# A change to a kernel

A Trainium2 kernel in raw Bass. Each change is traced through the code before it is run; then its result is given, and at the end why.

## The inputs

From the reference program:

~~~python
D_MODEL = 1024
BATCH = 1
SEQ = 2048
DEPTH = 1
CHUNK = 64
CONV_WIDTH = 3
D_CONV = D_MODEL
CONV_GROUPS = 16
HEAD_DIM = 64
N_Q_HEADS = 16
N_KV_HEADS = 2
GQA_GROUP = N_Q_HEADS // N_KV_HEADS
D_ATTN = N_Q_HEADS * HEAD_DIM
D_KV = N_KV_HEADS * HEAD_DIM
WINDOW = 128
WINDOW_CHUNKS = WINDOW // CHUNK
RMS_EPS = 1e-6
NEG_INF = -1e30
SPLIT_SIZES = (D_CONV, D_CONV, D_CONV, D_CONV,
               D_ATTN, D_KV, D_KV, D_ATTN,
               D_MODEL, D_MODEL)
SPLIT_POINTS = tuple(int(v) for v in np.cumsum(SPLIT_SIZES)[:-1])
D_IN_PROJ = int(sum(SPLIT_SIZES))
kernel_name = "hybrid_shortconv_swa_sink_gated_merge"
_drawn_inputs = setup_inputs
def setup_inputs(seed: int = 0) -> dict:
    key = jax.random.key(seed)
    ks = jax.random.split(key, 10)
    x = jax.random.normal(ks[0], (BATCH, SEQ, D_MODEL), jnp.float32)
    norm_pre = 1.0 + 0.05 * jax.random.normal(ks[1], (DEPTH, D_MODEL), jnp.float32)
    w_in = jax.random.normal(ks[2], (DEPTH, D_MODEL, D_IN_PROJ), jnp.float32) * D_MODEL ** -0.5
    conv_w = jax.random.normal(ks[3], (DEPTH, CONV_WIDTH, D_CONV), jnp.float32) * CONV_WIDTH ** -0.5
    sinks = 0.5 * jax.random.normal(ks[4], (DEPTH, N_Q_HEADS), jnp.float32)
    w_proj_a = jax.random.normal(ks[5], (DEPTH, D_CONV, D_MODEL), jnp.float32) * D_CONV ** -0.5
    w_proj_b = jax.random.normal(ks[6], (DEPTH, D_ATTN, D_MODEL), jnp.float32) * D_ATTN ** -0.5
    w_out = jax.random.normal(ks[7], (DEPTH, D_MODEL, D_MODEL), jnp.float32) * D_MODEL ** -0.5
    norm_post = 1.0 + 0.05 * jax.random.normal(ks[8], (DEPTH, D_MODEL), jnp.float32)
    return {"x": x, "norm_pre": norm_pre, "w_in": w_in, "conv_w": conv_w, "sinks": sinks,
            "w_proj_a": w_proj_a, "w_proj_b": w_proj_b, "w_out": w_out, "norm_post": norm_post}
def setup_inputs(seed=0):
    import zlib
    import numpy as np
    out = dict(_drawn_inputs(seed))
    spreads = {}
    factors = {'sinks': 8.0}
    for name, (base, spread) in spreads.items():
        noise = np.random.default_rng([zlib.crc32(name.encode()), seed]).standard_normal(out[name].shape)
        drawn = base * np.exp(spread * noise) if base else spread * noise
        out[name] = __import__('jax').numpy.asarray(drawn.astype(out[name].dtype))
    for name, factor in factors.items():
        out[name] = (out[name] * factor).astype(out[name].dtype)
    return out
~~~

## The kernel

This version passes the check below. Parts that the changes do not touch are left out, as marked.

~~~python
import concourse.bass as bass
from concourse import mybir
from contextlib import ExitStack
def hybrid_trunk(nc, x, norm_pre, w_in, conv_w, sinks, w_proj_a, w_proj_b, w_out, norm_post, out):
    f32, f32r = mybir.dt.float32, mybir.dt.float32r
    ACT, ALU, AX = mybir.ActivationFunctionType, mybir.AluOpType, mybir.AxisListType
    P = 128
    _, S, D = x.shape
    KT = D // P
    TB = 512
    NB = S // TB
    NT = TB // P
    CHUNK, HD = 64, 64
    NC = TB // CHUNK
    UNIT = 4
    NU = NC // UNIT
    NH = sinks.shape[1]
    NPAIR = NH // 2
# ... lines 19 to 24 stand in the diff
    C_XA, C_B, C_C, C_ZA, C_Q = 0, D, 2 * D, 3 * D, 4 * D
    C_K = 5 * D
    C_V = C_K + DKV
    C_ZB = C_V + DKV
# ... lines 29 to 32 left out
    J_KV = J_CA + 2 * KT
    J_AT = J_KV + 2
    J_CB = J_AT + 2 * NPAIR
    J_FIN = J_CB + 2 * KT
    NJ = J_FIN + KT
    U_CONV, U_CA, U_KV = 0, KT, 2 * KT
    U_AT = U_KV + 1
    U_CB = U_AT + NPAIR
    U_FIN = U_CB + KT
    NU01 = U_FIN + KT // 2
    win = w_in[0].rearrange("(t p) n -> p t n", p=P)
# ... lines 44 to 48 left out
    with ExitStack() as ctx:
        def sb(name, shape, dt=f32):
            return ctx.enter_context(nc.sbuf_tensor(name, shape, dt))
        def sem(name):
            return ctx.enter_context(nc.semaphore(name))
        h_hi, h_lo = sb("h_hi", [P, KT, TB], f32r), sb("h_lo", [P, KT, TB], f32r)
        u_hi, u_lo = sb("u_hi", [P, KT, TB], f32r), sb("u_lo", [P, KT, TB], f32r)
        m_hi, m_lo = sb("m_hi", [P, KT, TB], f32r), sb("m_lo", [P, KT, TB], f32r)
# ... lines 57 to 59 left out
        xn = m_a[:, :, :].rearrange("p k n -> p (k n)").rearrange("p (t d) -> p t d", t=NT)
        xa_s, th_c, sg_c, v_s, t_a, t_b, uf_c = (m_a[:, n, :] for n in range(7))
        w_raw = sb("w_raw", [P, 2, KT, P])
        w_hi, w_lo = sb("w_hi", [P, 2, KT, P], f32r), sb("w_lo", [P, 2, KT, P], f32r)
        work = sb("work", [P, KT, TB])
        y = work[:, :, :].rearrange("p k n -> p (k n)").rearrange("p (t d) -> p t d", t=NT)
        th, sg, u_f, p_s = ([work[:, 2 * n + k, :] for k in range(2)] for n in range(4))
# ... lines 67 to 73 stand in the diff
        xt = sb("xt", [P, 4, D])
        ident = sb("ident", [P, P])
        gpost = sb("gpost", [P, D])
        gpre = sb("gpre", [P, KT])
        taps = sb("taps", [P, CW, KT])
        sink = sb("sink", [P, NPAIR])
        nsink = sb("nsink", [P, NPAIR])
# ... lines 81 to 84 left out
        esink = sb("esink", [P, NU, UNIT])
        den = sb("den", [P, NU, UNIT])
        rden = sb("rden", [P, NU, UNIT])
# ... lines 88 to 94 stand in the diff
        bank = ctx.enter_context(nc.psum_tensor("bank", [P, 8, TB], f32))
        VAL, TR, SC = 2, 4, 6
        raw_loaded = [sem(f"raw_loaded{n}") for n in range(2)]
        whi_ready, wlo_ready = sem("whi_ready"), sem("wlo_ready")
        job_done = sem("job_done")
        drained = [sem(f"drained{n}") for n in range(3)]
        consts_loaded, consts_made = sem("consts_loaded"), sem("consts_made")
        pool_set, ident_ready = sem("pool_set"), sem("ident_ready")
        x_loaded = [sem(f"x_loaded{n}") for n in range(NT)]
        res_loaded = [sem(f"res_loaded{n}") for n in range(NT)]
        stored = [sem(f"stored{n}") for n in range(NT)]
        xsq_done, xms_done, xrs_ready, xn_ready = map(sem, ("xsq_done", "xms_done", "xrs_ready", "xn_ready"))
        xT_done, hhi_ready, hlo_ready = map(sem, ("xT_done", "hhi_ready", "hlo_ready"))
        tap2_done, tap1_done, tap0_done = map(sem, ("tap2_done", "tap1_done", "tap0_done"))
        tanh_ready, gate_ready, bgate_ready = map(sem, ("tanh_ready", "gate_ready", "bgate_ready"))
# ... lines 110 to 116 stand in the diff
        den_ready, rden_ready, probs_ready = map(sem, ("den_ready", "rden_ready", "probs_ready"))
        pT_done, pthi_ready, ptlo_ready, pv_done = map(sem, ("pT_done", "pthi_ready", "ptlo_ready", "pv_done"))
# ... lines 119 to 124 stand in the diff
        def column(tensor, k):
            return tensor[:, columns(k, 1)]
        def column2(tensor, n, k):
# ... lines 128 to 130 left out
        def f(ap):
            return ap.bitcast(f32)
# ... lines 133 to 138 left out
        def _(sp):
            def load(slot, parts):
                for dst, src in parts:
                    sp.dma_start(dst, src).then_inc(raw_loaded[slot], 16)
            def cols(slot, src, at):
                h = KT // 2
                return [(w_raw[:, slot, k * h:(k + 1) * h, :], src[:, k * h:(k + 1) * h, bass.ds(at, P)])
                        for k in (1, 0)]
            def head_cols(slot, base, j):
                return [(w_raw[:, slot, :, g * HD:(g + 1) * HD],
                         win[:, :, bass.ds(j * HD + base + g * NPAIR * HD, HD)]) for g in range(2)]
            def head_rows(slot, at):
                return [(w_raw[g * HD:(g + 1) * HD, slot, :, :], wpb[g][:, :, bass.ds(at, P)])
                        for g in (1, 0)]
            def rows(tiles, b, t):
                return tiles[b * NT + t] if isinstance(b, int) else tiles[bass.ds(b * NT + t, 1)].squeeze(0)
            def column(at):
                return at if isinstance(at, int) else sp.snap(at)
            def slot_free(b, j):
                sp.wait_ge(wlo_ready, b * NJ + j - 1)
# ... lines 159 to 161 left out
            def residual(b, t):
                sp.dma_start(xt[:, t, :], rows(x_tiles, b, t)).then_inc(res_loaded[t], 16)
            def conv(b, i, s0, s1, first=False):
                for s in range(s0, s1):
                    at = column(i * P + (C_XA, C_C, C_ZA, C_B)[s])
                    if not first:
# ... lines 168 to 174 stand in the diff
            def body(b, last):
                with sp.Fori(0, KT) as i:
                    for s, (src, c) in enumerate(((win, C_GA), (wpa, 0))):
                        at = column(i * P + c)
                        slot_free(b, i * 2 + J_CA + s)
                        load(s, cols(s, src, at))
# ... lines 181 to 201 stand in the diff
                        slot_free(b, i * 2 + J_FIN + s)
                        load(s, cols(s, wo, at))
                for t in range(NT):
                    if not last:
                        sp.wait_ge(xn_ready, b * NT + NT + t + 1)
                    residual(b, t)
                if not last:
                    conv(b + 1, 0, 0, 4)
# ... lines 210 to 216 stand in the diff
                        sp.wait_ge(stored[t], b * 16 + 16)
                else:
                    all_stored = sp.snap(b * 16 + 16)
                    slot_free(b + 1, 4 * (KT - 1))
                    for t in range(NT):
                        sp.wait_ge(stored[t], all_stored)
                    load(0, cols(0, win, (KT - 1) * P + C_XA))
                    conv(b + 1, KT - 1, 1, 4)
# ... lines 225 to 231 stand in the diff
                elif bk == 2:
                    pe.wait_ge(drained[2], b * KT + use + 1)
                else:
                    pe.wait_ge(uf_ready, b * 2 * KT + use + 1)
# ... lines 236 to 241 stand in the diff
                mm.then_inc(job_done, 1)
            def norm_transposes(b, i, at=SC):
                for s in range(2):
# ... lines 245 to 248 left out
            def out_transposes(b, i, s):
                pe.wait_ge(drained[s], b * NU01 + i + U_FIN + 2)
                if not (isinstance(i, int) and i == 0):
                    pe.wait_ge(rows_ready[s], b * (KT // 2) + i)
                for t in range(NT):
                    mm = nc.tensor.transpose(bank[:, TR + s, t * P:(t + 1) * P],
                                             o_s[:, s, t * P:(t + 1) * P], ident[:, :])
                mm.then_inc(oT_done, 1)
            def probs_transposes(b, j, after_values):
                for u in range(NU):
                    if after_values:
                        if u == 0:
                            pe.wait_ge(uf_ready, b * 2 * KT + j + KT + 1)
                    else:
                        pe.wait_ge(ptlo_ready, (b * NPAIR + j - 1) * NU + u + 1)
                    pe.wait_ge(probs_ready, (b * NPAIR + j) * NU + u + 1)
                    for c in range(UNIT):
# ... lines 266 to 280 stand in the diff
                pe.wait_ge(uf_ready, b * 2 * KT + i * 2 + KT + 1)
                for n in range(NC):
                    u, c = n // UNIT, n % UNIT
                    for m, (v, pt) in enumerate(((v_hi, pt_hi), (v_hi, pt_lo), (v_lo, pt_hi))):
                        mm = nc.tensor.matmul(bank[:, VAL + n // 2, n % 2 * 2 * P:(n % 2 + 1) * 2 * P], v[:, n, :],
# ... lines 286 to 291 stand in the diff
                    pe.wait_ge(hlo_ready, 2 * i - 2)
                norm_transposes(0, i, at=TR + i % 2 * 2)
            def body(b, last):
                for s in range(4):
                    job(b, s, s % 2, s, U_CONV, h_hi, h_lo,
                        ready=(lambda k: pe.wait_ge(hlo_ready, b * KT + k + 1)) if s == 0 else None)
# ... lines 298 to 300 left out
                with pe.Fori(0, KT) as i:
                    job(b, i * 2 + J_CA, 0, 0, i + U_CA, h_hi, h_lo)
                    pe.wait_ge(ulo_ready, b * 2 * KT + KT)
                    job(b, i * 2 + J_CA + 1, 1, 1, i + U_CA, u_hi, u_lo)
                job(b, J_KV, 0, 0, U_KV, h_hi, h_lo)
# ... lines 306 to 313 stand in the diff
                    for c in range(UNIT):
                        k0 = (u * UNIT + c) * CHUNK
                        mm = nc.tensor.transpose(bank[:, SC + u, c * P:(c + 1) * P], v_t[:, k0:k0 + 2 * CHUNK], ident[:, :])
# ... lines 317 to 361 stand in the diff
                    with pe.Fori(1, KT // 2) as i:
                        final(i)
# ... lines 364 to 369 stand in the diff
            def split_hi(b, j, slot, ahead=2):
                n = j + ahead
                act.wait_ge(raw_loaded[slot], b * (NJ * 16) + (n - slot) * 16 + 32)
# ... lines 373 to 385 stand in the diff
                    nc.scalar.activation(tile(h_hi, i * 2 + s), bank[:, at + s, :], ACT.Copy,
                                         scale=column(gpre, i * 2 + s)).then_inc(hhi_ready, 1)
            def probs_hi(b, j, par):
# ... lines 389 to 394 left out
            def exps(b, j, jcol):
                for u in range(NU):
                    act.wait_ge(negm_ready, (b * NPAIR + j) * NU + u + 1)
                    for c in range(UNIT):
                        nc.scalar.activation(p_s[u][:, c * P:(c + 1) * P], bank[:, SC + u, c * P:(c + 1) * P], ACT.Exp,
# ... lines 400 to 419 stand in the diff
                    split_hi(b, j, 0)
                    act.wait_ge(drained[1], b * NU01 + i + 1)
                    nc.scalar.activation(xa_s, bank[:, 0, :], ACT.Copy).then_inc(drained[0], 1)
# ... lines 423 to 428 left out
                with act.Fori(0, KT) as i:
                    j = i * 2 + J_CA
                    split_hi(b, j, 0)
                    act.wait_ge(res_added, b * NT + 1)
                    act.wait_ge(drained[1], b * NU01 + i + U_CA + 1)
# ... lines 434 to 453 stand in the diff
                def u_highs(i):
                    for k in range(2):
# ... lines 456 to 486 left out
                def merge(i, first=False):
                    j = i * 4 + J_CB
                    split_hi(b, j, 0)
                    act.wait_ge(drained[1], b * NU01 + i * 2 + U_CB + 1)
                    nc.scalar.activation(th[0], bank[:, 0, :], ACT.Tanh, scale=0.5).then_inc(drained[0], 1)
                    if first:
                        probs_hi(b, NPAIR - 1, 1)
                    split_hi(b, j + 1, 1)
                    nc.scalar.activation(th[1], bank[:, 1, :], ACT.Tanh, scale=0.5).then_inc(drained[1], 1)
                    if first:
                        u_highs(NPAIR // 2 - 1)
                    split_hi(b, j + 2, 0)
                    m_high(i, 0)
# ... lines 500 to 509 stand in the diff
                        split_hi(b, j, 0)
                    act.wait_ge(job_done, b * NJ + j + 1)
# ... lines 512 to 534 stand in the diff
            V = nc.vector
            def split_lo(b, j, slot, ahead=2):
                n = j + ahead
# ... lines 538 to 545 stand in the diff
                    dve.wait_ge(hhi_ready, b * KT + i * 2 + s + 1)
                    k = i * 2 + s
                    V.scalar_tensor_tensor(tile(h_lo, k), bank[:, at + s, :], column(gpre, k),
                                           f(tile(h_hi, k)), ALU.mult, ALU.subtract).then_inc(hlo_ready, 1)
            def u_low(b, n, k, uf):
                dve.wait_ge(uhi_ready, b * 2 * KT + n + 1)
# ... lines 552 to 570 stand in the diff
                    j = i * 4
                    n = b * KT + i
                    split_lo(b, j, 0)
# ... lines 574 to 599 left out
                with dve.Fori(0, KT) as i:
                    j = i * 2 + J_CA
                    split_lo(b, j, 0)
                    dve.wait_ge(drained[0], b * NU01 + i + U_CA + 2)
# ... lines 604 to 622 stand in the diff
                    dve.wait_ge(scores_done, n + 1)
                    V.tensor_scalar(bank[:, SC, 0:CHUNK], bank[:, SC, 0:CHUNK], mask0[:, :], None,
                                    ALU.add).then_inc(masked, 1)
                    dve.wait_ge(masked, b * NPAIR + j + 1)
# ... lines 627 to 652 left out
                def attended(i):
                    dve.wait_ge(pv_done, b * (NPAIR // 2) + i + 1)
                    dve.wait_ge(ulo_ready, b * 2 * KT + i * 2 + KT)
                    dve.wait_ge(drained[1], b * NU01 + i * 2 + U_AT + 3)
                    for k in range(2):
                        for g in range(2):
                            r = slice(g * HD, (g + 1) * HD)
# ... lines 660 to 666 stand in the diff
                    for k in range(2):
                        u_low(b, i * 2 + (KT + k), i * 2 + k, u_f[k])
                split_lo(b, J_AT, 0)
# ... lines 670 to 713 left out
                def merge(i, first=False):
                    j = i * 4 + J_CB
                    split_lo(b, j, 0)
                    if first:
                        probs_lo(NPAIR - 1, 1)
                    split_lo(b, j + 1, 1)
                    if first:
                        attended(NPAIR // 2 - 1)
                        u_lows(NPAIR // 2 - 1)
                    merge_tile(i, 0)
                    split_lo(b, j + 2, 0)
                    m_low(i, 0)
                    merge_tile(i, 1)
                    m_low(i, 1)
                    split_lo(b, j + 3, 1)
                merge(0, first=True)
                with dve.Fori(1, KT // 2) as i:
# ... lines 731 to 740 stand in the diff
                    V.tensor_copy(o_s[:, 1, :], bank[:, 1, :]).then_inc(drained[1], 1)
                    if split:
# ... lines 743 to 763 stand in the diff
            G = nc.gpsimd
            G.memset(ident[:, :], 0.0).then_inc(pool_set, 1)
            G.memset(mhalf[:, :], -0.5).then_inc(pool_set, 1)
            G.memset(inv_d[:, :], 1.0 / D).then_inc(pool_set, 1)
# ... lines 768 to 772 left out
            def rstd(ss, ms, rs, want, sums, done, ready):
                pool.wait_ge(sums, want)
                G.tensor_tensor(ms, ss, inv_d[:, 0:ss.shape[1]], ALU.mult).then_inc(ready[0], 1)
                pool.wait_ge(ready[0], done * 2 + 1)
                G.tensor_tensor(ms, ms, eps[:, 0:ss.shape[1]], ALU.add).then_inc(ready[0], 1)
# ... lines 778 to 800 stand in the diff
    import numpy as np
    import concourse.bacc as bacc
# ... lines 803 to 809 left out
    shape = arrays["x_dram"].shape
# ... lines 811 to 814 left out
~~~

## The check

Each version is built for the chip and then run in the instruction-level simulator with its race detector on. The run must end, and the outputs must be finite and agree with the reference within bounds. A version can fail by a data race, a semaphore race, a deadlock, NaN or inf, wrong values, a read of memory that it has not written, or a refusal by the build. The simulator fills memory that was never written with NaN and refuses most reads of bytes that still belong to an earlier tile.

## Change 1, to the kernel above

~~~diff
--- before.py
+++ after.py
@@ -19,6 +19,7 @@
     CW = conv_w.shape[1]
     DKV = (w_in.shape[2] - 8 * D) // 2
     SCALE = HD ** -0.5
+    WARM = 72
     EPS = 1e-6
     NEG = -1e30
     assert DKV == P and CW == 3 and NPAIR * HD * 2 == D
@@ -67,7 +68,7 @@
         o_s = sb("o_s", [P, 2, TB])
         cx = sb("cx", [P, CW - 1 + TB])
         cx_tail = sb("cx_tail", [P, KT, CW - 1])
-        k_hi, k_lo = sb("k_hi", [P, CHUNK + TB], f32r), sb("k_lo", [P, CHUNK + TB], f32r)
+        keys = sb("keys", [P, 2, CHUNK + TB], f32r)
         v_t = sb("v_t", [P, CHUNK + TB])
         v_hi, v_lo = sb("v_hi", [P, NC, P], f32r), sb("v_lo", [P, NC, P], f32r)
         q_hi, q_lo = sb("q_hi", [P, NC, P], f32r), sb("q_lo", [P, NC, P], f32r)
@@ -88,7 +89,7 @@
         ssx = sb("ssx", [P, NT])
         msx = sb("msx", [P, NT])
         rsx = sb("rsx", [P, NT])
-        sso = sb("sso", [P, NT])
+        sso, sso_end = sb("sso", [P, NT]), sb("sso_end", [P, NT])
         mso = sb("mso", [P, NT])
         rso = sb("rso", [P, NT])
         mhalf, inv_d, eps = sb("mhalf", [P, NT]), sb("inv_d", [P, NT]), sb("eps", [P, NT])
@@ -110,7 +111,7 @@
         uf_ready, uhi_ready, ulo_ready = map(sem, ("uf_ready", "uhi_ready", "ulo_ready"))
         kvhead_ready, khi_ready, vT_done, vhi_ready, vlo_ready = map(
             sem, ("kvhead_ready", "khi_ready", "vT_done", "vhi_ready", "vlo_ready"))
-        tails_moved, klo_tail_moved = sem("tails_moved"), sem("klo_tail_moved")
+        tails_moved = sem("tails_moved")
         qhi_ready = sem("qhi_ready")
         scores_done, masked, max_ready, negm_ready, exp_done = map(
             sem, ("scores_done", "masked", "max_ready", "negm_ready", "exp_done"))
@@ -119,6 +120,7 @@
         mf_ready, msum_ready, mhi_ready, mlo_ready = map(sem, ("mf_ready", "msum_ready", "mhi_ready", "mlo_ready"))
         oT_done, osq_done, oms_done, ors_ready, y_ready, res_added = map(
             sem, ("oT_done", "osq_done", "oms_done", "ors_ready", "y_ready", "res_added"))
+        last_scaled, last_added = sem("last_scaled"), sem("last_added")
         rows_ready = [sem(f"rows_ready{n}") for n in range(2)]
         def columns(at, n):
             return slice(at, at + n) if isinstance(at, int) else bass.ds(at, n)
@@ -168,7 +170,18 @@
                         slot_free(b, i * 4 + s)
                     load(s % 2, cols(s % 2, win, at))
             x_rows(0)
-            conv(0, 0, 0, 2, first=True)
+            conv(0, 0, 0, 1, first=True)
+            with nc.allow_non_contiguous_dma(reason="small constants, once"):
+                sp.dma_start(gpre[:, :], norm_pre[0].rearrange("(t p) -> p t", p=P)).then_inc(consts_loaded, 16)
+                for w in range(CW):
+                    sp.dma_start(taps[:, w, :], conv_w[0, w].rearrange("(t p) -> p t", p=P)).then_inc(consts_loaded, 16)
+                for a in range(2):
+                    for g in range(2):
+                        sp.dma_start(sink[a * HD:(a + 1) * HD, :].rearrange("p (i g) -> p i g", g=2)[:, :, g],
+                                     sinks.rearrange("o (g i a) -> g a o i", g=2, a=2)[g, a].to_broadcast(
+                                         [HD, NPAIR // 2])).then_inc(consts_loaded, 16)
+            sp.dma_start(gpost[:, :], norm_post[0:1, :].to_broadcast([P, D])).then_inc(consts_loaded, 16)
+            conv(0, 0, 1, 2, first=True)
             conv(0, 0, 2, 4)
             with sp.Fori(1, KT) as i:
                 conv(0, i, 0, 4)
@@ -181,21 +194,24 @@
                 for s, c in enumerate((C_K, C_V)):
                     slot_free(b, J_KV + s)
                     load(s, cols(s, win, c))
-                with sp.Fori(0, NPAIR) as j:
-                    for s, c in enumerate((C_Q, C_ZB)):
-                        slot_free(b, j * 2 + J_AT + s)
-                        load(s, head_cols(s, c, j))
+                with sp.Fori(0, NPAIR // 2) as i:
+                    for g in range(2):
+                        at = column(i * 2 * HD + (C_Q + g * NPAIR * HD))
+                        slot_free(b, i * 4 + J_AT + 2 * g)
+                        load(0, cols(0, win, at))
+                        slot_free(b, i * 4 + J_AT + 2 * g + 1)
+                        load(1, head_cols(1, C_ZB + g * HD, i * 2))
                 if not last:
                     x_rows(b + 1)
                 with sp.Fori(0, KT // 2) as i:
                     at = [column(i * 2 * P + s * P + C_GB) for s in range(2)]
-                    rows_b = [column(i * 2 * P + s * P) for s in range(2)]
+                    at_b = [column(i * 2 * P + s * P) for s in range(2)]
                     for s in range(2):
                         slot_free(b, i * 4 + J_CB + s)
                         load(s, cols(s, win, at[s]))
                     for s in range(2):
                         slot_free(b, i * 4 + J_CB + 2 + s)
-                        load(s, head_rows(s, rows_b[s]))
+                        load(s, head_rows(s, at_b[s]))
                 with sp.Fori(0, KT // 2) as i:
                     for s in range(2):
                         at = column(i * 2 * P + s * P)
@@ -210,7 +226,10 @@
                     with sp.Fori(1, KT - 1) as i:
                         conv(b + 1, i, 0, 4)
                 for t in range(NT):
-                    sp.wait_ge(res_added, b * NT + t + 2)
+                    if last and t == NT - 1:
+                        sp.wait_ge(last_added, 1)
+                    else:
+                        sp.wait_ge(res_added, b * NT + t + 2)
                     sp.dma_start(rows(out_tiles, b, t), xt[:, t, :]).then_inc(stored[t], 16)
                 if last:
                     for t in range(NT):
@@ -225,7 +244,7 @@
             blocks(sp, body)
         @block.tensor
         def _(pe):
-            def job(b, j, slot, bk, use, hi, lo, ready=None):
+            def job(b, j, slot, bk, use, hi, lo, ready=None, beside=None):
                 pe.wait_ge(wlo_ready, b * NJ + j + 1)
                 if bk < 2:
                     pe.wait_ge(drained[bk], b * NU01 + use + 1)
@@ -236,6 +255,8 @@
                 for k in range(KT):
                     if ready:
                         ready(k)
+                    if k == 2 and beside:
+                        beside()
                     for n, (w, a) in enumerate(((w_hi, hi), (w_hi, lo), (w_lo, hi))):
                         mm = nc.tensor.matmul(bank[:, bk, :], w[:, slot, k, :], a[:, k, :],
                                               start=(k == 0 and n == 0), stop=(k == KT - 1 and n == 2))
@@ -266,15 +287,15 @@
                         mm = nc.tensor.transpose(bank[:, TR + u, c * P:(c + 1) * P],
                                                  p_s[u][:, c * P:(c + 1) * P], ident[:, :])
                     mm.then_inc(pT_done, 1)
-            def scores(b, j):
+            def scores(b, j, g):
                 pe.wait_ge(drained[0], b * NU01 + j + U_AT + 2)
                 for u in range(NU):
                     for c in range(UNIT):
                         n = u * UNIT + c
                         k0 = n * CHUNK
-                        for m, (q, k) in enumerate(((q_hi, k_hi), (q_hi, k_lo), (q_lo, k_hi))):
+                        for m, q in enumerate((q_hi, q_lo)):
                             mm = nc.tensor.matmul(bank[:, SC + u, c * P:(c + 1) * P], q[:, n, :],
-                                                  k[:, k0:k0 + 2 * CHUNK], start=(m == 0), stop=(m == 2))
+                                                  keys[:, g, k0:k0 + 2 * CHUNK], start=(m == 0), stop=(m == 1))
                     mm.then_inc(scores_done, 1)
             def values(b, i):
                 pe.wait_ge(ptlo_ready, (b * NPAIR + i * 2 + 2) * NU)
@@ -286,6 +307,8 @@
                                               pt[:, :, u, c * P:(c + 1) * P], start=(m == 0), stop=(m == 2))
                 mm.then_inc(pv_done, 1)
             pe.wait_ge(ident_ready, 1)
+            with pe.Fori(0, WARM):
+                nc.tensor.transpose(bank[:, SC, 0:P], ident[:, :], ident[:, :])
             pe.wait_ge(xn_ready, NT)
             for i in range(KT // 2):
                 if i >= 2:
@@ -306,8 +329,8 @@
                 job(b, J_KV + 1, 1, 1, U_KV, h_hi, h_lo)
                 def query(j):
                     job(b, j * 2 + J_AT, 0, 0, j + U_AT, h_hi, h_lo)
-                def z_gate(j):
-                    job(b, j * 2 + J_AT + 1, 1, 1, j + U_AT, h_hi, h_lo)
+                def z_gate(j, beside=None):
+                    job(b, j * 2 + J_AT + 1, 1, 1, j + U_AT, h_hi, h_lo, beside=beside)
                 query(0)
                 pe.wait_ge(drained[1], b * NU01 + U_KV + 2)
                 for u in range(NU):
@@ -317,45 +340,39 @@
                     mm.then_inc(vT_done, 1)
                 z_gate(0)
                 pe.wait_ge(vlo_ready, b * NU + NU)
-                scores(b, 0)
+                scores(b, 0, 0)
                 query(1)
-                z_gate(1)
-                probs_transposes(b, 0, True)
-                scores(b, 1)
+                z_gate(1, lambda: probs_transposes(b, 0, True))
+                scores(b, 1, 1)
                 with pe.Fori(1, NPAIR // 2) as i:
                     j = i * 2
                     query(j)
-                    probs_transposes(b, j - 1, False)
-                    z_gate(j)
-                    scores(b, j)
+                    z_gate(j, lambda: probs_transposes(b, j - 1, False))
+                    scores(b, j, 0)
                     values(b, i - 1)
                     query(j + 1)
-                    z_gate(j + 1)
-                    probs_transposes(b, j, True)
-                    scores(b, j + 1)
-                def merge(i, between=None, ready=None):
+                    z_gate(j + 1, lambda: probs_transposes(b, j, True))
+                    scores(b, j + 1, 1)
+                def merge(i, first=False, ready=None):
                     job(b, i * 4 + J_CB, 0, 0, i * 2 + U_CB, h_hi, h_lo)
-                    if between:
-                        between[0]()
-                    job(b, i * 4 + J_CB + 1, 1, 1, i * 2 + U_CB, h_hi, h_lo)
-                    if between:
-                        between[1]()
+                    job(b, i * 4 + J_CB + 1, 1, 1, i * 2 + U_CB, h_hi, h_lo,
+                        beside=(lambda: probs_transposes(b, NPAIR - 1, False)) if first else None)
+                    if first:
+                        values(b, NPAIR // 2 - 1)
                     job(b, i * 4 + J_CB + 2, 0, 0, i * 2 + U_CB + 1, u_hi, u_lo, ready=ready)
                     job(b, i * 4 + J_CB + 3, 1, 1, i * 2 + U_CB + 1, u_hi, u_lo)
-                merge(0, (lambda: probs_transposes(b, NPAIR - 1, False), lambda: values(b, NPAIR // 2 - 1)),
-                      ready=lambda k: k >= KT - 2 and pe.wait_ge(ulo_ready, b * 2 * KT + KT + k + 1))
+                merge(0, first=True, ready=lambda k: k >= KT - 2 and pe.wait_ge(ulo_ready, b * 2 * KT + KT + k + 1))
                 with pe.Fori(1, KT // 2) as i:
                     merge(i)
                 def final(i, ready=None):
-                    job(b, i * 2 + J_FIN, 0, 0, i + U_FIN, m_hi, m_lo, ready=ready)
-                    job(b, i * 2 + J_FIN + 1, 1, 1, i + U_FIN, m_hi, m_lo)
-                    out_transposes(b, i, 0)
+                    job(b, i * 2 + J_FIN, 0, 0, i + U_FIN, m_hi, m_lo, ready=ready,
+                        beside=None if isinstance(i, int) and i == 0 else lambda: out_transposes(b, i - 1, 1))
+                    job(b, i * 2 + J_FIN + 1, 1, 1, i + U_FIN, m_hi, m_lo, beside=lambda: out_transposes(b, i, 0))
                     if not last:
                         pe.wait_ge(xn_ready, b * NT + 2 * NT)
                         if i:
                             pe.wait_ge(hlo_ready, b * KT + KT + i * 2)
                         norm_transposes(b + 1, i)
-                    out_transposes(b, i, 1)
                 pe.wait_ge(mlo_ready, b * KT + KT - 2)
                 final(0, ready=lambda k: k >= KT - 2 and pe.wait_ge(mlo_ready, b * KT + k + 1))
                 if last:
@@ -364,6 +381,7 @@
                 else:
                     for i in range(1, KT // 2):
                         final(i)
+                out_transposes(b, KT // 2 - 1, 1)
             blocks(pe, body)
         @block.scalar
         def _(act):
@@ -373,13 +391,11 @@
                 if ahead:
                     act.wait_ge(job_done, b * NJ + j + 1)
                 nc.scalar.activation(w_hi[:, slot], w_raw[:, slot], ACT.Copy).then_inc(whi_ready, 1)
-            def row_squares(b, first=False):
-                if not first:
-                    act.wait_ge(mlo_ready, b * KT)
-                for t in range(NT):
+            def row_squares(b, tiles):
+                for t in tiles:
                     act.wait_ge(x_loaded[t], b * 16 + 16)
-                    nc.scalar.activation(xn[:, t, :], xt[:, t, :], ACT.Square,
-                                         accum_out=ssx[:, t:t + 1]).then_inc(xsq_done, 1)
+                    nc.scalar.activation((q_hi, q_lo, v_hi, v_lo)[t][:, :, :].rearrange("p c n -> p (c n)"),
+                                         xt[:, t, :], ACT.Square, accum_out=ssx[:, t:t + 1]).then_inc(xsq_done, 1)
             def norm_hi(b, i, at=SC):
                 for s in range(2):
                     act.wait_ge(xT_done, b * KT + i * 2 + s + 1)
@@ -400,20 +416,13 @@
                                              bias=negm[:, u, c:c + 1], scale=SCALE, accum_out=esum[:, u, c:c + 1])
                     nc.scalar.activation(esink[:, u, :], negm[:, u, :], ACT.Exp,
                                          bias=jcol).then_inc(exp_done, 1)
-            with nc.allow_non_contiguous_dma(reason="small constants, once"):
-                act.dma_start(gpre[:, :], norm_pre[0].rearrange("(t p) -> p t", p=P)).then_inc(consts_loaded, 16)
-                for w in range(CW):
-                    act.dma_start(taps[:, w, :], conv_w[0, w].rearrange("(t p) -> p t", p=P)).then_inc(consts_loaded, 16)
-            act.dma_start(gpost[:, :], norm_post[0:1, :].to_broadcast([P, D])).then_inc(consts_loaded, 16)
-            for g in range(2):
-                act.dma_start(sink[g * HD:(g + 1) * HD, :],
-                             sinks[0:1, g * NPAIR:(g + 1) * NPAIR].to_broadcast([HD, NPAIR])).then_inc(consts_loaded, 16)
-            row_squares(0, first=True)
-            for s in range(2):
-                split_hi(0, s, s, ahead=0)
-            act.wait_ge(consts_loaded, 16 * (CW + 4))
+            row_squares(0, range(NT))
+            split_hi(0, 0, 0, ahead=0)
+            act.wait_ge(consts_loaded, 16 * (CW + 6))
             for i in range(KT // 2):
                 norm_hi(0, i, at=TR + i % 2 * 2)
+                if i == 1:
+                    split_hi(0, 1, 1, ahead=0)
             def body(b, last):
                 with act.Fori(0, KT) as i:
                     j = i * 4
@@ -434,20 +443,23 @@
                     nc.scalar.activation(th[0], bank[:, 0, :], ACT.Tanh, scale=0.5).then_inc(drained[0], 1)
                     split_hi(b, j + 1, 1)
                 act.wait_ge(kvhead_ready, 1)
-                nc.scalar.activation(k_hi[:, 0:CHUNK], f(k_hi[:, TB:TB + CHUNK]), ACT.Copy)
+                nc.scalar.activation(keys[:, :, 0:CHUNK], f(keys[:, :, TB:TB + CHUNK]), ACT.Copy)
                 nc.scalar.activation(v_t[:, 0:CHUNK], v_t[:, TB:TB + CHUNK], ACT.Copy).then_inc(tails_moved, 1)
                 split_hi(b, J_KV, 0)
                 act.wait_ge(tails_moved, b + 1)
-                nc.scalar.activation(k_hi[:, CHUNK:], bank[:, 0, :], ACT.Copy).then_inc(khi_ready, 1)
+                for g in range(2):
+                    r = slice(g * HD, (g + 1) * HD)
+                    nc.scalar.activation(keys[r, g, CHUNK:], bank[r, 0, :], ACT.Copy).then_inc(khi_ready, 1)
                 split_hi(b, J_KV + 1, 1)
                 nc.scalar.activation(v_t[:, CHUNK:], bank[:, 1, :], ACT.Copy).then_inc(drained[1], 1)
                 def q_high(j):
                     act.wait_ge(job_done, b * NJ + j * 2 + J_AT + 1)
                     q = bank[:, 0, :].rearrange("p (c n) -> p c n", n=CHUNK)
-                    for g in range(2):
-                        r = slice(g * HD, (g + 1) * HD)
-                        i_ = nc.scalar.activation(q_hi[r, :, g * CHUNK:(g + 1) * CHUNK], q[r], ACT.Copy)
-                    i_.then_inc(qhi_ready, 1)
+                    for own in (True, False):
+                        for a in range(2):
+                            r = slice(a * HD, (a + 1) * HD)
+                            to = r if own else slice((1 - a) * HD, (2 - a) * HD)
+                            nc.scalar.activation(q_hi[to, :, a * CHUNK:(a + 1) * CHUNK], q[r], ACT.Copy).then_inc(qhi_ready, 1)
                 def z_tanh(j):
                     act.wait_ge(drained[1], b * NU01 + j + U_AT + 1)
                     nc.scalar.activation(th[0], bank[:, 1, :], ACT.Tanh, scale=0.5).then_inc(tanh_ready, 1)
@@ -500,10 +512,12 @@
                     split_hi(b, j + 3, 1)
                     m_high(i, 1)
                 merge(0, first=True)
+                if not last:
+                    row_squares(b + 1, range(NT // 2))
                 with act.Fori(1, KT // 2) as i:
                     merge(i)
                 if not last:
-                    row_squares(b + 1)
+                    row_squares(b + 1, range(NT // 2, NT))
                 def final(i, split=True):
                     j = i * 2 + J_FIN
                     if split:
@@ -512,23 +526,38 @@
                     if not (isinstance(i, int) and i == 0):
                         act.wait_ge(oT_done, b * KT + i * 2 - 1)
                     nc.scalar.activation(o_s[:, 0, :], bank[:, 0, :], ACT.Copy).then_inc(drained[0], 1)
-                    if split:
-                        split_hi(b, j + 1, 1)
                     act.wait_ge(oT_done, b * KT + i * 2 + 1)
                     nc.scalar.activation(y[:, :, columns(i * 2 * P, P)],
                                          bank[:, TR, :].rearrange("p (t n) -> p t n", n=P), ACT.Copy
                                          ).then_inc(rows_ready[0], 1)
+                    if split:
+                        split_hi(b, j + 1, 1)
                     if not last:
                         norm_hi(b + 1, i)
+                def out_squares(src, t, sums):
+                    to = (u_lo if last else m_lo)[:, 2 * t:2 * t + 2, :].rearrange("p a n -> p (a n)")
+                    nc.scalar.activation(to[:, 0:src.shape[1]], src, ACT.Square, accum_out=sums).then_inc(osq_done, 1)
                 final(0)
                 with act.Fori(1, KT // 2 - 1) as i:
                     final(i)
                 final(KT // 2 - 1, split=not last)
-                for k in range(2):
-                    act.wait_ge(rows_ready[k], b * (KT // 2) + KT // 2)
-                for t in range(NT):
-                    nc.scalar.activation(m_lo[:, 2 * t:2 * t + 2, :].rearrange("p a n -> p (a n)"), y[:, t, :], ACT.Square,
-                                         accum_out=sso[:, t:t + 1]).then_inc(osq_done, 1)
+                if not last:
+                    for k in range(2):
+                        act.wait_ge(rows_ready[k], b * (KT // 2) + KT // 2)
+                    for t in range(NT):
+                        out_squares(y[:, t, :], t, sso[:, t:t + 1])
+                else:
+                    act.wait_ge(rows_ready[0], (b + 1) * (KT // 2))
+                    act.wait_ge(rows_ready[1], (b + 1) * (KT // 2) - 1)
+                    for t in range(NT):
+                        out_squares(y[:, t, 0:D - P], t, sso[:, t:t + 1])
+                    act.wait_ge(oT_done, (b + 1) * KT)
+                    act.wait_ge(osq_done, (b + 1) * NT)
+                    for t in range(NT):
+                        out_squares(bank[:, TR + 1, t * P:(t + 1) * P], t, sso_end[:, t:t + 1])
+                    t = NT - 1
+                    act.wait_ge(ors_ready, NB * NT)
+                    nc.scalar.activation(y[:, t, :], xn[:, t, :], ACT.Copy, scale=rso[:, t:t + 1]).then_inc(y_ready, 1)
             blocks(act, body)
         @block.vector
         def _(dve):
@@ -538,8 +567,8 @@
                 dve.wait_ge(whi_ready, b * NJ + n + 1)
                 V.tensor_tensor(w_lo[:, slot], w_raw[:, slot], f(w_hi[:, slot]), ALU.subtract).then_inc(wlo_ready, 1)
             def row_scale(b):
-                dve.wait_ge(xrs_ready, b + 1)
                 for t in range(NT):
+                    dve.wait_ge(xrs_ready, b * NT + t + 1)
                     V.tensor_scalar(xn[:, t, :], xt[:, t, :], rsx[:, t:t + 1], None, ALU.mult).then_inc(xn_ready, 1)
             def norm_lo(b, i, at=SC):
                 for s in range(2):
@@ -552,19 +581,18 @@
                 V.scalar_tensor_tensor(tile(u_lo, k), uf, 0.5, f(tile(u_hi, k)), ALU.mult,
                                        ALU.subtract).then_inc(ulo_ready, 1)
             V.memset(cx_tail[:, :, :], 0.0).then_inc(drained[0], 1)
-            V.memset(k_hi[:, TB:TB + CHUNK].bitcast(mybir.dt.uint32), 0).then_inc(drained[1], 1)
-            V.memset(k_lo[:, TB:TB + CHUNK].bitcast(mybir.dt.uint32), 0).then_inc(drained[2], 1)
+            V.memset(keys[:, :, TB:TB + CHUNK].bitcast(mybir.dt.uint32), 0).then_inc(drained[1], 1)
+            V.memset(sso_end[:, :], 0.0).then_inc(drained[2], 1)
             V.memset(v_t[:, TB:TB + CHUNK], 0.0).then_inc(kvhead_ready, 1)
-            V.memset(q_hi[:, :, :].bitcast(mybir.dt.uint32), 0)
-            V.memset(q_lo[:, :, :].bitcast(mybir.dt.uint32), 0)
             V.memset(mask0[:, :], NEG).then_inc(uf_ready, 1)
-            dve.wait_ge(consts_loaded, 16 * (CW + 4))
-            V.tensor_scalar(nsink[:, :], sink[:, :], -1.0, None, ALU.mult).then_inc(consts_made, 1)
             row_scale(0)
-            for s in range(2):
-                split_lo(0, s, s, ahead=0)
+            split_lo(0, 0, 0, ahead=0)
+            dve.wait_ge(consts_loaded, 16 * (CW + 6))
             for i in range(KT // 2):
                 norm_lo(0, i, at=TR + i % 2 * 2)
+                if i == 1:
+                    split_lo(0, 1, 1, ahead=0)
+            V.tensor_scalar(nsink[:, :], sink[:, :], -1.0, None, ALU.mult).then_inc(consts_made, 1)
             dve.wait_ge(consts_made, 1)
             def body(b, last):
                 with dve.Fori(0, KT) as i:
@@ -604,19 +632,22 @@
                     dve.wait_ge(job_done, b * NJ + j + 2)
                     V.scalar_tensor_tensor(tile(m_a, i), th[0], 1.0, bank[:, 1, :], ALU.add, ALU.mult).then_inc(drained[1], 1)
                     split_lo(b, j + 1, 1)
-                V.tensor_copy(k_lo[:, 0:CHUNK], f(k_lo[:, TB:TB + CHUNK])).then_inc(klo_tail_moved, 1)
-                dve.wait_ge(khi_ready, b + 1)
-                dve.wait_ge(klo_tail_moved, b + 1)
-                V.tensor_tensor(k_lo[:, CHUNK:], bank[:, 0, :], f(k_hi[:, CHUNK:]), ALU.subtract).then_inc(drained[0], 1)
+                dve.wait_ge(khi_ready, b * 2 + 2)
+                for g in range(2):
+                    r, other = slice(g * HD, (g + 1) * HD), slice((1 - g) * HD, (2 - g) * HD)
+                    i_ = V.tensor_tensor(keys[other, g, CHUNK:], bank[r, 0, :], f(keys[r, g, CHUNK:]), ALU.subtract)
+                i_.then_inc(drained[0], 1)
                 split_lo(b, J_KV, 0)
                 split_lo(b, J_KV + 1, 1)
                 def q_low(j):
-                    dve.wait_ge(qhi_ready, b * NPAIR + j + 1)
                     q = bank[:, 0, :].rearrange("p (c n) -> p c n", n=CHUNK)
-                    for g in range(2):
-                        r = slice(g * HD, (g + 1) * HD)
-                        d = (r, slice(None), slice(g * CHUNK, (g + 1) * CHUNK))
-                        i_ = V.tensor_tensor(q_lo[d], q[r], f(q_hi[d]), ALU.subtract)
+                    for a in range(2):
+                        r, n = slice(a * HD, (a + 1) * HD), slice(a * CHUNK, (a + 1) * CHUNK)
+                        dve.wait_ge(qhi_ready, (b * NPAIR + j) * 4 + a + 1)
+                        for half in range(2):
+                            if a == 1 and half == 1:
+                                dve.wait_ge(qhi_ready, (b * NPAIR + j) * 4 + 4)
+                            i_ = V.tensor_tensor(q_lo[half * HD:(half + 1) * HD, :, n], q[r], f(q_hi[r, :, n]), ALU.subtract)
                     i_.then_inc(drained[0], 1)
                 def maxima(j):
                     n = (b * NPAIR + j) * NU
@@ -660,7 +691,7 @@
                             i_ = V.tensor_tensor(
                                 u_f[k][r].rearrange("p (c n) -> p c n", n=CHUNK),
                                 bank[r, VAL:VAL + 4, :].rearrange("p a (c j n) -> p (a c) j n", j=2, n=P)
-                                [:, :, k, g * CHUNK:(g + 1) * CHUNK],
+                                [:, :, g, k * CHUNK:(k + 1) * CHUNK],
                                 sg[k][r].rearrange("p (c n) -> p c n", n=CHUNK), ALU.mult)
                         i_.then_inc(uf_ready, 1)
                 def u_lows(i):
@@ -731,10 +762,21 @@
                     merge(i)
                 if not last:
                     row_scale(b + 1)
+                def odd_rows(i):
+                    dve.wait_ge(oT_done, b * KT + i * 2 + 2)
+                    V.tensor_scalar(y[:, :, columns(i * 2 * P + P, P)], bank[:, TR + 1, :].rearrange("p (t n) -> p t n", n=P),
+                                    1.0, None, ALU.mult).then_inc(rows_ready[1], 1)
                 def final(i, split=True):
                     j = i * 2 + J_FIN
+                    if not (isinstance(i, int) and i == 0):
+                        odd_rows(i - 1)
                     if split:
                         split_lo(b, j, 0)
+                    elif last:
+                        for k in range(2):
+                            dve.wait_ge(rows_ready[k], (b + 1) * (KT // 2) - k)
+                        V.tensor_tensor(xn[:, :, 0:D - P], y[:, :, 0:D - P],
+                                        gpost[:, 0:D - P].unsqueeze(1).to_broadcast([P, NT, D - P]), ALU.mult)
                     dve.wait_ge(job_done, b * NJ + j + 2)
                     if not (isinstance(i, int) and i == 0):
                         dve.wait_ge(oT_done, b * KT + i * 2)
@@ -743,21 +785,26 @@
                         split_lo(b, j + 1, 1)
                     if not last:
                         norm_lo(b + 1, i)
-                    dve.wait_ge(oT_done, b * KT + i * 2 + 2)
-                    V.tensor_scalar(y[:, :, columns(i * 2 * P + P, P)], bank[:, TR + 1, :].rearrange("p (t n) -> p t n", n=P),
-                                    1.0, None, ALU.mult).then_inc(rows_ready[1], 1)
                 final(0)
                 with dve.Fori(1, KT // 2 - 1) as i:
                     final(i)
                 final(KT // 2 - 1, split=not last)
-                if last:
-                    for t in range(NT):
+                if not last:
+                    odd_rows(KT // 2 - 1)
+                else:
+                    dve.wait_ge(oT_done, b * KT + KT)
+                    V.tensor_tensor(xn[:, :, D - P:], bank[:, TR + 1, :].rearrange("p (t n) -> p t n", n=P),
+                                    gpost[:, D - P:].unsqueeze(1).to_broadcast([P, NT, P]), ALU.mult).then_inc(last_scaled, 1)
+                    dve.wait_ge(osq_done, NB * NT + NT)
+                    V.tensor_tensor(mso[:, :], sso[:, :], sso_end[:, :], ALU.add).then_inc(oms_done, 1)
+                    dve.wait_ge(oms_done, NT * 2 * (NB - 1) + 1)
+                    V.tensor_scalar(mso[:, :], mso[:, :], 1.0 / D, EPS, ALU.mult, ALU.add).then_inc(oms_done, 1)
+                    dve.wait_ge(last_scaled, 1)
+                    for t in range(NT - 1):
                         dve.wait_ge(ors_ready, b * NT + t + 1)
-                        V.scalar_tensor_tensor(y[:, t, :], y[:, t, :], rso[:, t:t + 1], gpost[:, :], ALU.mult,
-                                               ALU.mult).then_inc(y_ready, 1)
-                        dve.wait_ge(y_ready, (NB - 1) * NT * 2 + t + 1)
                         dve.wait_ge(res_loaded[t], b * 16 + 16)
-                        V.tensor_tensor(xt[:, t, :], y[:, t, :], xt[:, t, :], ALU.add).then_inc(res_added, 1)
+                        V.scalar_tensor_tensor(xt[:, t, :], xn[:, t, :], rso[:, t:t + 1], xt[:, t, :], ALU.mult,
+                                               ALU.add).then_inc(res_added, 1)
             blocks(dve, body)
         @block.gpsimd
         def _(pool):
@@ -778,23 +825,32 @@
                 pool.wait_ge(ready[0], done * 2 + 2)
                 G.tensor_tensor(rs, ms, mhalf[:, 0:ss.shape[1]], ALU.pow).then_inc(ready[1], 1)
             def row_rstd(b):
-                rstd(ssx[:, :], msx[:, :], rsx[:, :], b * NT + NT, xsq_done, b, (xms_done, xrs_ready))
+                for t in range(NT):
+                    c = slice(t, t + 1)
+                    rstd(ssx[:, c], msx[:, c], rsx[:, c], b * NT + t + 1, xsq_done, b * NT + t, (xms_done, xrs_ready))
             row_rstd(0)
             def body(b, last):
                 if not last:
                     row_rstd(b + 1)
                 for t in range(NT):
                     c = slice(t, t + 1)
+                    if last:
+                        pool.wait_ge(oms_done, NT * 2 * (NB - 1) + 2)
+                        G.tensor_tensor(rso[:, c], mso[:, c], mhalf[:, c], ALU.pow).then_inc(ors_ready, 1)
+                        continue
                     rstd(sso[:, c], mso[:, c], rso[:, c], b * NT + t + 1, osq_done, b * NT + t, (oms_done, ors_ready))
-                    if not last:
-                        n = (b * NT + t) * 2
-                        G.tensor_tensor(y[:, t, :], y[:, t, :], gpost[:, :], ALU.mult).then_inc(y_ready, 1)
-                        pool.wait_ge(ors_ready, b * NT + t + 1)
-                        pool.wait_ge(y_ready, n + 1)
-                        G.tensor_tensor(y[:, t, :], y[:, t, :], rso[:, c].to_broadcast([P, D]), ALU.mult).then_inc(y_ready, 1)
-                        pool.wait_ge(y_ready, n + 2)
-                        pool.wait_ge(res_loaded[t], b * 16 + 16)
-                        G.tensor_tensor(xt[:, t, :], y[:, t, :], xt[:, t, :], ALU.add).then_inc(res_added, 1)
+                    n = (b * NT + t) * 2
+                    G.tensor_tensor(y[:, t, :], y[:, t, :], gpost[:, :], ALU.mult).then_inc(y_ready, 1)
+                    pool.wait_ge(ors_ready, b * NT + t + 1)
+                    pool.wait_ge(y_ready, n + 1)
+                    G.tensor_tensor(y[:, t, :], y[:, t, :], rso[:, c].to_broadcast([P, D]), ALU.mult).then_inc(y_ready, 1)
+                    pool.wait_ge(y_ready, n + 2)
+                    pool.wait_ge(res_loaded[t], b * 16 + 16)
+                    G.tensor_tensor(xt[:, t, :], y[:, t, :], xt[:, t, :], ALU.add).then_inc(res_added, 1)
+                if last:
+                    pool.wait_ge(y_ready, (NB - 1) * NT * 2 + 1)
+                    pool.wait_ge(res_loaded[NT - 1], b * 16 + 16)
+                    G.tensor_tensor(xt[:, NT - 1, :], y[:, NT - 1, :], xt[:, NT - 1, :], ALU.add).then_inc(last_added, 1)
             blocks(pool, body)
 INPUTS = ["x", "norm_pre", "w_in", "conv_w", "sinks", "w_proj_a", "w_proj_b", "w_out", "norm_post"]
 def kernel(**inputs):
~~~

### Trace

**Step 1. The hunks in order.**
- WARM = 72. `k_hi`/`k_lo` become `keys [P,2,576]`. `sso_end` is added. `klo_tail_moved` goes; `last_scaled` and `last_added` come.
- SP: constants move here from ACT, with `sink` in a new layout. Query weights become 128 contiguous columns, and the z columns use `C_ZB + g*HD`. The last store waits on `last_added`.
- PE: `beside` at k == 2; two-matmul scores; a warm-up loop into bank SC; `out_transposes(…,1)` delayed.
- ACT: squares go to `q_hi, q_lo, v_hi, v_lo`; four q copies; a new tail for the last block.
- DVE: `keys` lows, `q_low`, swapped indices in `attended`, `odd_rows`, a new tail.
- Pool: per-tile `row_rstd`; last block only `pow` and one add.

**Step 2. Head mapping.** Job j = 2i+g loads `i*2*HD + (C_Q + g*NPAIR*HD)`, that is heads 8g+2i and 8g+2i+1, both of KV head g. For j=3 these are heads 10 and 11. The z weights for j=2i+k are heads 8g+2i+k in partition half g. `attended` reads rows g, job index g, columns `k*CHUNK`: head 8g+2i+k. The gate matches. `sink` row half a, column 2i+g, comes from "(g i a)": head 8g+2i+a, the row order of q. The mapping is consistent.

**Step 3. Score algebra.** ACT writes k_hi at `keys[r, g]`; DVE writes k_lo at `keys[other, g]`. `q_hi` and `q_lo` hold each head in both halves. Then `q_hi` gives hi·hi + hi·lo, and `q_lo` gives lo·hi + lo·lo. All 128 rows and columns of both q buffers are written, so dropping the zero memsets leaves no hole, even after squares overwrite them. Operands: the two inputs of each subtraction start in the same quadrant; only the output moves by 64.

**Step 4. Keys tail.** The memset of `keys[:, :, TB:]` precedes `kvhead_ready` on DVE. ACT copies both halves, and the v copy increments `tails_moved` to b+1 before `keys[r, g, CHUNK:]` is written. DVE waits for `khi_ready` at b*2+2, two increments per block, so its overwrite of the tail follows the copy. Nothing still waits on `klo_tail_moved`.

**Step 5. q handshake.** `qhi_ready` gains four per job. For the first job DVE waits 1, then 2, then 4. Own-half copies are increments 1 and 2, exactly what the lows read. The last low waits 4, so `drained[0]` also covers the cross copies and ACT's reads of bank 0.

One oddity: cross copy a=0 may read bank 0, rows 0–63, while DVE reads the same rows. Both are reads with no data order needed. The Trainium skill's PSUM page says two engines reading one bank and quadrant at once collide on silicon. Whether the simulator flags a read against a read is not shown, so this stays open as a risk.

**Step 6. Startup counts.** Constants: 1 gpre + 3 taps + 4 sink + 1 gpost = 9 = CW+6. Job 1's weight split moves after i == 1, but PE's transposes need only `hlo_ready` 2 at i=2, and SP's job-1 load has no wait. Startup does not cycle. Warm-up transposes write bank 6 and are overwritten by PE itself at i=1.

**Step 7. Squares' scratch.** After `merge(0)`, ACT has waited for job completions later than the last scores, so q is free. `v_hi`/`v_lo` are written after all merges, past `values(3)`. Sizes: 8*128 = 1024 = D. `row_scale` overwrites `m_a` without the old `mlo_ready` guard in ACT; DVE's own `m_low`s precede it, and the merge helpers' exact waits are left out. `xrs_ready` is now b*NT+t+1, matched by `done = b*NT + t`.

**Step 8. `beside` in attention.** Can PE wait for probabilities that need its unfinished job? `z_gate(1)` now holds at k=2 for `probs_ready` of job 0; `uf_ready` needs 9 = 1+8, already met. The old even jobs ran `probs_transposes` before `z_gate`, so there those engines could make probabilities before the gate's completion. For odd jobs the ACT and DVE order is in left-out lines (456–486, 670–713). The printed lines show no cycle. Transposes land in TR banks, away from the accumulating bank 1.

**Step 9. Final jobs.** The oT order is (0,0), (0,1), (1,0)…, so (i,0) is 2i+1 and (i,1) is 2i+2. At i=1, the first job at k=2 needs `drained[1]` from `final(0)`, then DVE's `odd_rows(0)` waits oT 2 and goes on to `split_lo`. That split serves a job two ahead, so no cycle. In i=3's second job, `out_transposes(3,0)` needs ACT's bank 0 copy, which does not need the second job. ACT copies y before `split_hi(j+1)`, so `rows_ready[0]` advances. The trailing (3,1) needs `rows_ready[1]` ≥ b*4+3, given by `odd_rows(2)`.

**Step 10. Last block (b=3).** DVE waits `rows_ready` 16 and 15, and multiplies columns 0–895; these are tiles 0–6, all written. PE's second job does not depend on that multiply. oT 32 then admits the last tile from bank TR+1.
- `osq_done`: 12 + 4 + 4 = 20 = NB*NT+NT.
- `oms_done`: 24 from Pool, then 25 and 26 from DVE; the waits are 25 and 26. Pool's earlier increments precede DVE's through `res_added` 13, which ACT awaited.
- `ors_ready` 16, `y_ready` 24+1, `res_added` 1+12+3 = 16 for t=2; t=3 uses `last_added`.

Scratch is `u_lo`, no longer read by PE, whereas `m_lo` would be. ACT's read of `xn` tile 3 follows DVE's write through `oms_done` 26 and `ors_ready`. ACT's squares and DVE's multiply may both read bank TR+1 at once: the second instance of step 5's read-only overlap.

**Step 11. Weighing.** No counted wait disagrees and no unwritten bytes are read. What remains is the two unordered read pairs in PSUM, which conflict in no data but could be called a bank conflict, and the unseen ACT and DVE order behind step 8. The riskiest new access is `keys[other, g, CHUNK:]`, closed by `dve.wait_ge(khi_ready, b * 2 + 2)`. The forecast is a pass, with a bank conflict as the main alternative.

Verdict before the run: it passes the check (chance of passing: 73 in 100).

### Result

The version failed with a data race.

~~~text
PsumBankConflict: PSUM bank conflict (core 0): DVE READ(bank) and the earlier Activation READ(bank) both use PSUM bank 0, partitions 0-31, and nothing orders them: the earlier instruction is Activation instruction #105 and engine DVE is only synchronized with Activation instructions through #103.
Prior Instruction I-3858 : ACT Activation out=[dt.float32r@q_hi_set+65536:[[1024, 64], [128, 8], [1, 64]]] in=[dt.float32@bank_set:[[4096, 64], [1, 512]], 0, 1, 0] func=ActivationFunctionType.Copy  update:S[qhi_ready]++1
Current Instruction I-5181 : DVE TensorTensor wait:S[qhi_ready]>=R[DVE_tmp_5178] out=[dt.float32r@q_lo_set:[[1024, 64], [128, 8], [1, 64]]] in=[dt.float32@bank_set:[[4096, 64], [1, 512]], dt.float32@q_hi_set:[[1024, 64], [128, 8], [1, 64]]] op=AluOpType.subtract 
~~~

## Trying a fix

Step 5 names this pair: Activation #105 is `q_high`'s cross copy for a=0, while DVE's wait for one `qhi_ready` covers only #103. `q_low` must wait for all four copies before reading bank 0. Step 10's pair on bank TR+1 needs `last_scaled` awaited on ACT.

~~~diff
--- before.py
+++ after.py
@@ -554,4 +554,5 @@
                     act.wait_ge(oT_done, (b + 1) * KT)
                     act.wait_ge(osq_done, (b + 1) * NT)
+                    act.wait_ge(last_scaled, 1)
                     for t in range(NT):
                         out_squares(bank[:, TR + 1, t * P:(t + 1) * P], t, sso_end[:, t:t + 1])
@@ -642,10 +643,8 @@
                 def q_low(j):
                     q = bank[:, 0, :].rearrange("p (c n) -> p c n", n=CHUNK)
+                    dve.wait_ge(qhi_ready, (b * NPAIR + j) * 4 + 4)
                     for a in range(2):
                         r, n = slice(a * HD, (a + 1) * HD), slice(a * CHUNK, (a + 1) * CHUNK)
-                        dve.wait_ge(qhi_ready, (b * NPAIR + j) * 4 + a + 1)
                         for half in range(2):
-                            if a == 1 and half == 1:
-                                dve.wait_ge(qhi_ready, (b * NPAIR + j) * 4 + 4)
                             i_ = V.tensor_tensor(q_lo[half * HD:(half + 1) * HD, :, n], q[r], f(q_hi[r, :, n]), ALU.subtract)
                     i_.then_inc(drained[0], 1)
~~~

Four `qhi_ready` increments per job put every ACT read of bank 0 before the first DVE read. In the tail, the multiply that raises `last_scaled` needs `oT_done` and earlier rows, not ACT's bank squares, so the added wait closes no cycle. The counts of other semaphores are unchanged. The remaining risk is a fault that the first message hid, mainly the left-out ACT and DVE order around the `beside` transposes. A pass is more likely than not. Chance of passing: 77 in 100.

The patched version passed the check.

The pass confirms that four `qhi_ready` increments order bank 0's readers, and that neither wait closes a cycle in the simulator; the patched version was not run on a chip. It cures the fault. A wait for three would have sufficed for the `a=0` lows, so their overlap with the last cross copy is given up. The tail's `last_scaled` wait removes only an overlap on bank TR+1 that the rule forbids; no run tested that hunk alone.

## Why change 1 failed

The deciding rule is on the Trainium skill's PSUM page, and the message agrees with it: two engines may not use one bank and quadrant at once, reads against reads included. The data dependency was correctly ordered.

Before the change `q_high` incremented `qhi_ready` only on the second of its two copies, and DVE waited for that, so both of ACT's reads were done.

On a chip the results can be harmed if the accesses overlap: the page reports ACT-read with DVE-read raising `PSUM_COLLISION` (status 1004) and returning wrong data. Not run there.

The trace in hindsight. Step 5 found the pair and cited the page's ban, then left it open because the simulator's treatment of two reads "is not shown". The page includes reads explicitly, and the waits 1, 2, 4 already showed no order. Step 11 went wrong by ranking this below a pass.

Step 5 also missed the same fault on rows 64–127: the `a=1`, half 0 subtraction waits only for 2, while cross copy `a=1` is the fourth increment, so Step 11's count of two unordered pairs is short. The hoisted wait covers this pair too.

Step 10 treated a second place the same way: `out_squares(bank[:, TR + 1, ...])` on ACT and the `last_scaled` multiply on DVE both start from `oT_done` 32 with no order between them. That is a likely second conflict, which the failing run did not reach. In the patched version `act.wait_ge(last_scaled, 1)` stands before the squares, so DVE's read ends first. The multiply waits for nothing that those squares supply.

To carry over. When a handshake is split into finer increments so that a consumer starts earlier, check every remaining PSUM access of the producer in that bank and quadrant, reads included, not only the data the consumer needs.
